# A change to a kernel

A Trainium2 kernel in Tile for eight cores. Each change is traced through the code before it is run; then its result is given, and at the end why.

## The inputs

From the reference program:

~~~python
D_MODEL = 1024
BATCH = 1
SEQ = 512
DEPTH = 2
CHUNK = 64
Q_BLOCK = 128
N_MIXERS = 2
N_CONV_LAYERS = (DEPTH + 1) // 2
N_ATTN_LAYERS = DEPTH // 2
CONV_WIDTH = 31
N_HEADS = 8
HEAD_DIM = D_MODEL // N_HEADS // 2
V_DIM = 2 * HEAD_DIM
N_GROUPS = 4
EXPERTS_PER_GROUP = 8
N_EXPERTS = N_GROUPS * EXPERTS_PER_GROUP
TOP_K = 2
D_EXPERT = D_MODEL // 2
ROW_BLOCK = 256
EPS = 1e-6
kernel_name = "hybrid_conv_diffattn_hmoe"
_drawn_inputs = setup_float32
def setup_float32(seed: int = 0) -> dict:
    key = jax.random.key(0)
    ks = iter(jax.random.split(key, 32))
    f32 = jnp.float32
    def nrm(shape, scale):
        return jax.random.normal(next(ks), shape, f32) * scale
    def gain(shape):
        return 1.0 + nrm(shape, 0.02)
    D, NC, NA = D_MODEL, N_CONV_LAYERS, N_ATTN_LAYERS
    return {
        "x": nrm((BATCH, SEQ, D), 1.0),
        "norm1_g": gain((DEPTH, D)),
        "norm2_g": gain((DEPTH, D)),
        "conv_w_in": nrm((NC, D, 2 * D), D ** -0.5),
        "conv_b_in": nrm((NC, 2 * D), 0.02),
        "conv_dw": nrm((NC, CONV_WIDTH, D), CONV_WIDTH ** -0.5),
        "conv_dw_b": nrm((NC, D), 0.02),
        "conv_ln_g": gain((NC, D)),
        "conv_ln_b": nrm((NC, D), 0.02),
        "conv_w_out": nrm((NC, D, D), D ** -0.5),
        "conv_b_out": nrm((NC, D), 0.02),
        "attn_w_qkv": nrm((NA, D, 3 * D), D ** -0.5),
        "attn_q_g": gain((NA, HEAD_DIM)),
        "attn_k_g": gain((NA, HEAD_DIM)),
        "attn_lq1": nrm((NA, HEAD_DIM), 0.1),
        "attn_lk1": nrm((NA, HEAD_DIM), 0.1),
        "attn_lq2": nrm((NA, HEAD_DIM), 0.1),
        "attn_lk2": nrm((NA, HEAD_DIM), 0.1),
        "attn_subln_g": gain((NA, V_DIM)),
        "attn_w_o": nrm((NA, D, D), D ** -0.5),
        "moe_w_grp": nrm((DEPTH, D, N_GROUPS), D ** -0.5),
        "moe_b_grp": nrm((DEPTH, N_GROUPS), 0.01),
        "moe_w_exp": nrm((DEPTH, D, N_EXPERTS), D ** -0.5),
        "moe_b_exp": nrm((DEPTH, N_EXPERTS), 0.01),
        "moe_w1": nrm((DEPTH, N_EXPERTS, D, D_EXPERT), D ** -0.5),
        "moe_w3": nrm((DEPTH, N_EXPERTS, D, D_EXPERT), D ** -0.5),
        "moe_w2": nrm((DEPTH, N_EXPERTS, D_EXPERT, D), D_EXPERT ** -0.5),
    }
def setup_float32(seed=0):
    import zlib
    import numpy as np
    out = dict(_drawn_inputs(seed))
    spreads = {}
    factors = {'attn_q_g': 4.045,
     'attn_k_g': 3.078,
     'attn_lq1': 5.234,
     'attn_subln_g': 2.832,
     'moe_b_grp': 8.0,
     'moe_b_exp': 3.95}
    for name, (base, spread) in spreads.items():
        noise = np.random.default_rng([zlib.crc32(name.encode()), seed]).standard_normal(out[name].shape)
        drawn = base * np.exp(spread * noise) if base else spread * noise
        out[name] = __import__('jax').numpy.asarray(drawn.astype(out[name].dtype))
    for name, factor in factors.items():
        out[name] = (out[name] * factor).astype(out[name].dtype)
    return out
def setup_inputs():
    return {k: jnp.asarray(v).astype(jnp.bfloat16) for k, v in setup_float32(0).items()}
~~~

## The kernel

This version passes the check below. Parts that the changes do not touch are left out, as marked.

~~~python
import math
import concourse.bass as bass
import concourse.tile as tile
from concourse import mybir
from concourse.kernels.custom_comms.mesh import (
    tile_mesh_allgather_device,
    tile_mesh_alltoall_device,
)
F32 = mybir.dt.float32
BF = mybir.dt.bfloat16
FH = mybir.dt.float16
I32 = mybir.dt.int32
AF = mybir.ActivationFunctionType
OP = mybir.AluOpType
AX = mybir.AxisListType
E8 = ("core_a", "core_b", "hbm")
GROUPS = [list(range(8))]
EPS = 1e-6
LAM_INIT = 0.8 - 0.6 * math.exp(-0.3)
ENGINES = [getattr(mybir.EngineType, n) for n in ("Pool", "Activation", "PE", "DVE", "SP")]
CW = 31
NDVE = 7
CAP = 64
D = 1024
K8 = 8
def input_shard_spec():
    return {
        "moe_w1": (None, E8, None, None),
        "moe_w3": (None, E8, None, None),
        "moe_w2": (None, E8, None, None),
        "conv_dw": (None, None, E8),
        "conv_dw_b": (None, E8),
    }
SET_EXP = "natural_log_exp_and_others"
SET_SILU = "silu_and_others"
SET_SIG = "sigmoid_and_others"
class Act:
    def __init__(self, tc):
        self.tc, self.nc = tc, tc.nc
        self.since, self.pre = [], None
    def _order(self, a, b):
        self.tc.add_manual_dep(
            a.ins,
            b.ins.name,
            mybir.DependencyInfo(mybir.DependencyClass.NoSync, mybir.DependencyReason.DATA),
            reason="activation table",
        )
    def table(self, name):
        i = self.nc.scalar.preload_act_table_set(name)
        for p in self.since + ([self.pre] if self.pre is not None else []):
            self._order(i, p)
        self.since, self.pre = [], i
    def fence(self):
        self.since, self.pre = [], None
    def _add(self, i):
        if self.pre is not None:
            self._order(i, self.pre)
        self.since.append(i)
        return i
    def activation(self, *a, **k):
        return self._add(self.nc.scalar.activation(*a, **k))
    def copy(self, *a, **k):
        return self._add(self.nc.scalar.copy(*a, **k))
class Kern:
    def __init__(self, tc, ins, outs):
        self.tc, self.nc, self.ins, self.out = tc, tc.nc, ins, outs[0]
        self.act = Act(tc)
        self.wq = []
    def ps(self, shape, dt=F32, name="p"):
        return self.psA.tile(shape, dt, tag="p", name=name)
    def pss(self, shape, dt=F32, name="s"):
        return self.psB.tile(shape, dt, tag="s", bufs=1, name=name)
    def rstd(self, out, ss, n):
        nc = self.nc
        lt = self.tmp.tile(list(out.shape), F32, tag="lnt%d" % out.free_size(), name="lnt")
        self.act.activation(lt[:], ss, AF.Ln, bias=self.eps[: out.shape[0], :], scale=1.0 / n)
        self.act.activation(out, lt[:], AF.Exp, scale=-0.5)
    def warm(self, src, n, after=None):
        for i in range(n):
            m = self.nc.tensor.matmul(self.wps[:, 0 : src.free_size()], self.ones128[:], src, start=True, stop=True)
            if after is not None:
                self.order(m, after)
    def order(self, a, b):
        self.tc.add_manual_dep(
            a.ins,
            b.ins.name,
            mybir.DependencyInfo(mybir.DependencyClass.NoSync, mybir.DependencyReason.DATA),
            reason="order",
        )
    def build(self):
        tc, nc, ins = self.tc, self.nc, self.ins
        from contextlib import ExitStack
        with ExitStack() as st:
            P = lambda name, bufs: st.enter_context(tc.sbuf_pool(name=name, bufs=bufs))
# ... lines 95 to 100 left out
            self.wps = self.psB.tile([128, 512], F32, tag="warm", name="wps")
# ... lines 102 to 106 left out
    def setup(self):
        tc, nc, ins = self.tc, self.nc, self.ins
        c = self.const
        scr = self.wpool.tile([128, 12288], BF, tag="w", name="scr")
# ... lines 111 to 113 left out
        sa = self.big.tile([128, 4096], BF, tag="a8", bufs=1, name="sa")
        sb = self.big.tile([128, 4096], BF, tag="b8", bufs=1, name="sb")
# ... lines 116 to 122 left out
        self.junk = self.big.tile([128, 2, D], BF, tag="xg", name="junk")
        for t in range(4):
            nc.sync.dma_start(out=self.x_all[:, t, :], in_=ins["x"][0, t * 128 : (t + 1) * 128, :])
        pid = nc.sync.partition_id()
        self.pid = pid
        def ident(dt, name):
            t = c.tile([128, 128], dt, name=name)
            nc.gpsimd.memset(t[:], 1.0)
            nc.gpsimd.affine_select(
                out=t[:], in_=t[:], compare_op=OP.is_equal, fill=0.0, base=0, pattern=[[-1, 128]], channel_multiplier=1
            )
            return t
        self.ones128 = c.tile([128, 128], BF, name="ones128")
        nc.vector.memset(self.ones128[:], 1.0 / 128)
        self.zero = c.tile([128, 512], BF, name="zero")
# ... lines 138 to 140 left out
        rows = self.rows = c.tile([128, 128], BF, name="rows")
        rowb = self.rowb = c.tile([128, 128], BF, name="rowb")
        nc.vector.memset(rows[:], 0.0)
        nc.vector.memset(rowb[:], 0.0)
        r = lambda ap: ap.rearrange("(k p) -> k p", p=128)
        g = nc.gpsimd
        a = nc.scalar
        a.dma_start(out=rows[0:8, :], in_=r(ins["norm1_g"][0, :]))
        a.dma_start(out=rows[26:57, :], in_=ins["conv_dw"][0, :, :])
        a.dma_start(out=rows[57:58, :], in_=ins["conv_dw_b"][0:1, :])
        nc.sync.dma_start(out=rowb[24:25, :], in_=ins["conv_b_in"][0:1, bass.ds(pid * 128, 128)])
        nc.sync.dma_start(out=rowb[25:26, :], in_=ins["conv_b_in"][0:1, bass.ds(pid * 128 + 1024, 128)])
        self.id_f = ident(F32, "id_f")
        g.dma_start(out=rowb[8:16, :], in_=r(ins["conv_ln_g"][0, :]))
        g.dma_start(out=rowb[16:24, :], in_=r(ins["conv_ln_b"][0, :]))
        for i in range(2):
            g.dma_start(out=rowb[58:59, i * 64 : i * 64 + 64], in_=ins["attn_q_g"][0:1, :])
            g.dma_start(out=rowb[59:60, i * 64 : i * 64 + 64], in_=ins["attn_k_g"][0:1, :])
        g.dma_start(out=rowb[60:61, :], in_=ins["attn_subln_g"][0:1, :])
        for l in range(2):
            g.dma_start(out=rowb[64 + 8 * l : 72 + 8 * l, :], in_=r(ins["norm2_g"][l, :]))
        self.w_in = self.big.tile([128, K8, 256], BF, tag="Y", name="w_in")
        wv = ins["conv_w_in"][0].rearrange("(k p) n -> p k n", p=128)
        pida = nc.scalar.partition_id()
        nc.scalar.dma_start(out=self.w_in[:, :, 128:256], in_=wv[:, :, bass.ds(pida * 128 + 1024, 128)])
        nc.scalar.dma_start(out=self.w_in[:, :, 0:128], in_=wv[:, :, bass.ds(pida * 128, 128)])
        self.xo = c.tile([128, 512], BF, name="xo")
        for h in range(2):
            nc.sync.dma_start(
                out=self.xo[h * 64 : h * 64 + 64, :],
                in_=ins["x"][0, bass.ds(pid * 64, 64), h * 512 : h * 512 + 512],
            )
        self.w_out = self.big.tile([128, K8, D], BF, tag="wo", name="w_out")
        for k in range(K8):
            self.wload(self.w_out[:, k, :], ins["conv_w_out"][0, k * 128 : k * 128 + 128, :])
        def bc(vec, name, dma=nc.gpsimd.dma_start):
            t = c.tile([128, 512], BF, name=name)
            for h in range(2):
                dma(
                    out=t[h * 64 : h * 64 + 64, :],
                    in_=vec[:, h * 512 : h * 512 + 512].to_broadcast([64, 512]),
                )
            return t
        self.b_out = bc(ins["conv_b_out"][0:1, :], "b_out")
        self.g2 = [bc(ins["norm2_g"][0:1, :], "g2_0"), None]
        self.wr, self.br = [None, None], [None, None]
        def router(l, dma=nc.gpsimd.dma_start):
            w = self.tmp.tile([128, K8, 64], BF, tag=("hTo", "sqq")[l], bufs=l + 1, name="wr%d" % l)[:, :, 0:36]
            dma(out=w[:, :, 0:4], in_=ins["moe_w_grp"][l].rearrange("(k p) n -> p k n", p=128))
            dma(out=w[:, :, 4:36], in_=ins["moe_w_exp"][l].rearrange("(k p) n -> p k n", p=128))
            b = c.tile([128, 36], BF, name="br%d" % l)
            dma(out=b[:, 0:4], in_=ins["moe_b_grp"][l : l + 1, :].to_broadcast([128, 4]))
            dma(out=b[:, 4:36], in_=ins["moe_b_exp"][l : l + 1, :].to_broadcast([128, 32]))
            self.br[l] = b
            self.wr[l] = w
        router(0)
        def late(after):
            def dma(**k):
                i = nc.gpsimd.dma_start(**k)
                tc.add_manual_dep(
                    i.ins,
                    after.ins.name,
                    mybir.DependencyInfo(mybir.DependencyClass.Sync, mybir.DependencyReason.DATA),
                    reason="quiet time",
                )
            self.g1 = bc(ins["norm1_g"][1:2, :], "g1", dma)
            self.lv = c.tile([128, 4, 64], BF, name="lv")
            for i, n in enumerate(["attn_lq1", "attn_lk1", "attn_lq2", "attn_lk2"]):
                dma(out=self.lv[:, i, :], in_=ins[n][0:1, :].to_broadcast([128, 64]))
            router(1, dma)
            self.g2[1] = bc(ins["norm2_g"][1:2, :], "g2_1", dma)
            self.router_gain(1)
        self.late = late
        self.wqkv = c.tile([128, K8, 384], BF, name="wqkv")
        self.eps = c.tile([128, 1], F32, name="eps")
        nc.vector.memset(self.eps[:], EPS)
        self.mean_w = c.tile([128, 128], BF, name="mean_w")
        nc.vector.memset(self.mean_w[:], 1.0 / 1024)
        self.id_h = ident(FH, "id_h")
        self.ones_f = c.tile([128, 128], F32, name="ones_f")
        nc.vector.memset(self.ones_f[:], 1.0)
        self.msq_w = c.tile([128, 128], BF, name="msq_w")
        nc.vector.memset(self.msq_w[:], 0.25)
        self.pair = c.tile([128, 128], F32, name="pair")
        idf = self.id_f
        nc.vector.tensor_copy(self.pair[:], idf[:])
        nc.vector.tensor_copy(self.pair[0:64, 64:128], idf[0:64, 0:64])
        nc.vector.tensor_copy(self.pair[64:128, 0:64], idf[64:128, 64:128])
        self.E = c.tile([128, 64], BF, name="E")
        for p0 in (0, 64):
            nc.vector.tensor_copy(self.E[p0 : p0 + 64, :], idf[p0 : p0 + 64, p0 : p0 + 64])
        self.U = c.tile([128, 128], BF, name="U")
        self.ones0 = c.tile([128, 128], BF, name="ones0")
        nc.gpsimd.memset(self.U[:], 1.0)
        for h in range(2):
            s = self.U[:, h * 64 : h * 64 + 64]
            nc.gpsimd.affine_select(
                out=s, in_=s, compare_op=OP.is_ge, fill=0.0, base=-1, pattern=[[1, 64]], channel_multiplier=-1
            )
        nc.vector.memset(self.ones0[0:64, :], 1.0)
        nc.vector.memset(self.ones0[64:128, :], 0.0)
        self.blk64 = c.tile([128, 128], BF, name="blk64")
        nc.vector.memset(self.blk64[:], 0.0)
        for i in range(2):
            nc.vector.memset(self.blk64[i * 64 : i * 64 + 64, i * 64 : i * 64 + 64], 1.0 / 64)
        self.iota1 = c.tile([128, CAP], FH, name="iota1")
        nc.gpsimd.iota(self.iota1[:], [[1, CAP]], base=1, channel_multiplier=0, allow_small_or_imprecise_dtypes=True)
        self.mL = c.tile([128, 128], BF, name="mL")
        self.mR = c.tile([128, 64], BF, name="mR")
        nc.gpsimd.memset(self.mL[:], 0.0)
        for c0 in range(2):
            nc.gpsimd.memset(self.mL[c0 * 64 : c0 * 64 + 1, 0:64], 1.0)
        nc.gpsimd.memset(self.mR[:], -1e30)
    def wload(self, out, in_, after=None):
        i = self.nc.sync.dma_start(out=out, in_=in_)
        if after is not None:
            self.tc.add_manual_dep(
                i.ins,
                after.ins.name,
                mybir.DependencyInfo(mybir.DependencyClass.Sync, mybir.DependencyReason.DATA),
                reason="exchange first",
            )
        elif len(self.wq) >= 4:
            self.tc.add_manual_dep(
                i.ins,
                self.wq[-4].ins.name,
                mybir.DependencyInfo(mybir.DependencyClass.Sync, mybir.DependencyReason.DATA),
                reason="weights in flight",
            )
        self.wq.append(i)
    def load_experts(self, l):
        ins = self.ins
        res = []
        for e in range(4):
            w = self.wpool.tile([128, 12288], BF, tag="w", name="w%d%d" % (l, e))
# ... lines 276 to 279 left out
        def chunks():
            for e in range(4):
                for wt, n, step in zip(res[e], ("moe_w1", "moe_w3", "moe_w2"), (2, 2, 1)):
                    src = ins[n][l, e].rearrange("(k p) f -> p k f", p=128)
                    for k in range(0, wt.shape[1], step):
                        after = yield
                        self.wload(wt[:, k : k + step, :], src[:, k : k + step, :], after)
# ... lines 287 to 289 left out
    def issue(self, it, n, after=None):
        left = 4
        for _ in range(n):
            try:
                it.send(after)
            except StopIteration:
                return
            left -= 1
            if left == 0:
                after = None
    def conv(self):
        tc, nc, ins = self.tc, self.nc, self.ins
        c, tmp = self.const, self.tmp
        self.act.table(SET_EXP)
        xT = self.xT
        for t in range(4):
            tp = self.ps([128, 8, 128], BF, name="tpx")
            for k in range(K8):
                nc.tensor.transpose(tp[:, k, :], self.x_all[:, t, k * 128 : k * 128 + 128], self.id_bf[:])
            nc.vector.tensor_copy(xT[:, :, t * 128 : t * 128 + 128], tp[:])
        tp = self.pss([128, 128], BF, name="tp")
        lastt = nc.tensor.transpose(tp[:], self.rows[:], self.id_bf[:])
        cols = self.cols = c.tile([128, 128], F32, name="cols")
# ... lines 313 to 319 left out
        NPE = CW - NDVE
        tap2 = c.tile([128, 2, NPE, 2], BF, name="tap2")
        nc.vector.tensor_copy(tap2[:], tq[:, :, 26 + NDVE : 26 + CW].unsqueeze(3).to_broadcast([128, 2, NPE, 2]))
        whi, wlo = self.wg[:, 0], self.wg[:, 1]
        for k in range(K8):
            self.whi_last = self.act.activation(
                whi[:, k, :], self.w_in[:, k, :], AF.Copy, scale=self.c_g1[:, k : k + 1]
# ... lines 327 to 330 left out
        ss = c.tile([128, 4], F32, name="ssx")
        rs = c.tile([128, 4], F32, name="rsx")
        for t in range(4):
            i = self.act.activation(self.junk[:, t % 2, :], self.x_all[:, t, :], AF.Square, accum_out=ss[:, t : t + 1])
            if t == 3:
                self.order(i, self.whi_last)
        self.rstd(rs[:], ss[:], D)
        pa = self.ps([128, 512], name="pa")
        pg = self.ps([128, 512], name="pg")
        mains = ((pg, slice(128, 256)), (pa, slice(0, 128)))
        for p, cs in mains:
            for k in range(K8):
                if p is pg and k == 6:
                    prs = self.ps([128, 512], name="prs")
                    rr4 = tmp.tile([128, 4, 128], F32, tag="f512", bufs=4, name="rr4")
# ... lines 346 to 355 left out
        self.dg = self.big.tile([128, 2 * NPE, 64], BF, tag="pp", name="dg")
# ... lines 357 to 361 left out
        )
        self.order(dgi, lastw)
        tp = self.pss([128, 128], BF, name="tpb")
        nc.tensor.transpose(tp[:], self.rowb[:], self.id_bf[:])
        colb = c.tile([128, 128], F32, name="colb")
# ... lines 367 to 369 left out
        self.qg = c.tile([128, 1], F32, name="qg")
        nc.vector.tensor_scalar(self.qg[:], colb[:, 58:59], 0.125, None, op0=OP.mult)
        self.kg = colb[:, 59:60]
        self.sg = c.tile([128, 1], F32, name="sg")
        nc.vector.tensor_scalar(self.sg[:], colb[:, 60:61], 1.0 - LAM_INIT, None, op0=OP.mult)
        rsb = tmp.tile([128, 512], F32, tag="f512", bufs=4, name="rsb")
        self.act.copy(rsb[:], prs[:])
        self.act.table(SET_SIG)
        self.warm(self.zero[:], 7, lastp)
        gv = tmp.tile([128, 512], F32, tag="f512", bufs=4, name="gv")
        av = tmp.tile([128, 512], F32, tag="f512", bufs=4, name="av")
        sg = tmp.tile([128, 512], F32, tag="f512", bufs=4, name="sg")
        self.W0, self.it0 = self.load_experts(0)
        self.issue(self.it0, 14)
        PAD = CW - 1
        u32 = self.u32
        uA, uB = self.uhi, self.ulo
        for u in (u32, uA, uB):
            nc.vector.memset(u[:, 0:PAD], 0.0)
        for q in range(2):
            sl = slice(q * 256, q * 256 + 256)
            su = slice(PAD + q * 256, PAD + q * 256 + 256)
            nc.vector.tensor_tensor(gv[:, sl], pg[:, sl], rsb[:, sl], op=OP.mult)
            self.act.activation(sg[:, sl], gv[:, sl], AF.Sigmoid, bias=colb[:, 25:26])
        for q in range(2):
            sl = slice(q * 256, q * 256 + 256)
            su = slice(PAD + q * 256, PAD + q * 256 + 256)
            nc.vector.tensor_tensor(av[:, sl], pa[:, sl], rsb[:, sl], op=OP.mult)
            nc.vector.scalar_tensor_tensor(
                u32[:, su], av[:, sl], colb[:, 24:25], sg[:, sl], op0=OP.add, op1=OP.mult
            )
            lo, hi = slice(0, 64), slice(64, 128)
            self.act.copy(uA[lo, su], u32[lo, su])
            self.act.copy(uB[hi, su], u32[hi, su])
            nc.vector.tensor_tensor(uA[hi, su], u32[lo, su], uA[lo, su], op=OP.subtract)
            lastb = nc.gpsimd.tensor_tensor(uB[lo, su], u32[hi, su], uB[hi, su], op=OP.subtract)
        self.colb = colb
        self.order(self.router_gain(0), lastb)
        acc = tmp.tile([128, 512], F32, tag="f512", bufs=4, name="acc")
        nc.vector.tensor_scalar(
            acc[:], u32[:, 0:512], self.cols[:, 26:27], self.cols[:, 57:58], op0=OP.mult, op1=OP.add
        )
        for j in range(1, NDVE):
            self.last_tap = nc.vector.scalar_tensor_tensor(
                acc[:], u32[:, j : j + 512], self.cols[:, 26 + j : 27 + j], acc[:], op0=OP.mult, op1=OP.add
            )
        vs, vr = self.vs, self.vr
        for ch in range(2):
            pc = self.ps([128, 256], name="pc%d" % ch)
            for j in range(NDVE, CW):
                for hh, u in enumerate((uA, uB)):
                    nc.tensor.matmul(
                        pc[hh * 64 : hh * 64 + 64, :],
                        self.dg[:, hh * NPE + j - NDVE, :],
                        u[:, j + ch * 256 : j + ch * 256 + 256],
                        start=j == NDVE,
                        stop=j == CW - 1,
                        skip_group_check=True,
                    )
            cs = slice(ch * 256, ch * 256 + 256)
            nc.vector.tensor_tensor(vs[:].rearrange("p s t -> p (s t)")[:, cs], pc[:], acc[:, cs], op=OP.add)
        tile_mesh_alltoall_device(tc, vr[:], vs[:], replica_groups=GROUPS)
        self.act.table(SET_EXP)
        vh, sq = self.vh, self.sq
        i = nc.vector.tensor_copy(vh[:], vr[:])
        self.issue(self.it0, 13, i)
        self.act.activation(sq[:], vr[:], AF.Square, scale=1.0 / 16)
        pm = self.pss([128, 64], name="pm")
        pq = self.ps([128, 64], name="pq")
        for k in range(8):
# ... lines 440 to 443 left out
        mean = tmp.tile([128, 64], F32, tag="mean", bufs=1, name="mean")
        nm2 = tmp.tile([128, 64], F32, tag="nm2", bufs=1, name="nm2")
        var = tmp.tile([128, 64], F32, tag="var", bufs=1, name="var")
        rl = tmp.tile([128, 64], F32, tag="rl", bufs=1, name="rl")
        nc.vector.tensor_copy(mean[:], pm[:])
        nc.vector.scalar_tensor_tensor(nm2[:], mean[:], -1.0, mean[:], op0=OP.mult, op1=OP.mult)
        nc.vector.tensor_tensor(var[:], pq[:], nm2[:], op=OP.add)
        lt = tmp.tile([128, 64], F32, tag="lt64", bufs=1, name="lt64")
        lv = nc.vector.tensor_scalar(var[:], var[:], 0.0, EPS, op0=OP.max, op1=OP.add)
        self.act.activation(lt[:], var[:], AF.Ln)
        self.act.activation(rl[:], lt[:], AF.Exp, scale=-0.5)
        self.act.table(SET_SILU)
        z = tmp.tile([128, 8, 64], F32, tag="f512", bufs=4, name="z")
        zi = nc.vector.tensor_tensor(z[:], vr[:], mean[:].unsqueeze(1).to_broadcast([128, 8, 64]), op=OP.subtract)
        self.order(zi, lv)
        s32 = tmp.tile([128, 8, 64], F32, tag="f512", bufs=4, name="s32")
        shi, slo = self.shi, self.slo
        py = self.ps([128, 512], name="py")
        for k in range(8):
            nc.vector.scalar_tensor_tensor(
                z[:, k, :], z[:, k, :], self.c_lng[:, k : k + 1], rl[:], op0=OP.mult, op1=OP.mult
            )
            self.act.activation(s32[:, k, :], z[:, k, :], AF.Silu, bias=self.c_lnb[:, k : k + 1])
        for k in range(0, 8, 2):
            sl = slice(k, k + 2)
            nc.vector.tensor_copy(shi[:, sl, :], s32[:, sl, :])
            nc.vector.tensor_tensor(slo[:, sl, :], s32[:, sl, :], shi[:, sl, :], op=OP.subtract)
        self.act.table(SET_EXP)
        self.proj(py, [shi, slo], self.w_out)
        xb = tmp.tile([128, 512], F32, tag="f512", bufs=4, name="xb")
        nc.gpsimd.tensor_tensor(xb[:], self.xo[:], self.b_out[:], op=OP.add)
        self.xr = c.tile([128, 512], F32, name="xr")
        for i in range(2):
            cs = slice(i * 256, i * 256 + 256)
            nc.vector.tensor_tensor(self.xr[:, cs], py[:, cs], xb[:, cs], op=OP.add)
    def router_gain(self, l):
        w = self.const.tile([128, K8, 36], F32, name="wrg%d" % l)
        i = self.nc.gpsimd.tensor_tensor(
            w[:],
            self.wr[l],
            self.colb[:, 64 + 8 * l : 72 + 8 * l].unsqueeze(2).to_broadcast([128, K8, 36]),
            op=OP.mult,
        )
        self.wr[l] = w
        return i
    def proj(self, py, parts, w):
        nc = self.nc
        n, first = len(parts), None
        for k in range(8):
            for i, s in enumerate(parts):
                for h in range(2):
                    m = nc.tensor.matmul(
                        py[h * 64 : h * 64 + 64, :],
                        s[:, k, :],
                        w[:, k, h * 512 : h * 512 + 512],
                        start=k == 0 and i == 0,
                        stop=k == 7 and i == n - 1,
                        skip_group_check=True,
                    )
                    first = first or m
        return first
    def norm_own(self, g, name):
        nc, tmp = self.nc, self.tmp
        ss = tmp.tile([128, 2], F32, tag="ss1", name="ss1")
        junk = tmp.tile([128, 512], BF, tag="junk5", bufs=1, name="junk5")
        pt = self.pss([128, 1], name="pt")
        for i in range(2):
            cs = slice(i * 256, i * 256 + 256)
            self.act.activation(junk[:, cs], self.xr[:, cs], AF.Square, accum_out=ss[:, i : i + 1])
        for i in range(2):
            nc.tensor.matmul(pt[:], self.pair[:], ss[:, i : i + 1], start=i == 0, stop=i == 1)
        rs = tmp.tile([128, 1], F32, tag="rs1", name="rs1")
        self.rstd(rs[:], pt[:], D)
        h = tmp.tile([128, 512], FH, tag="hown", bufs=1, name=name)
        def half(i):
            cs = slice(i * 256, i * 256 + 256)
            return nc.vector.scalar_tensor_tensor(h[:, cs], self.xr[:, cs], rs[:], g[:, cs], op0=OP.mult, op1=OP.mult)
        return h, rs, half
    def logits(self, l):
        nc, tmp = self.nc, self.tmp
        pl = self.ps([128, 36], name="pl")
        hd = tmp.tile([128, 8, 64], F32, tag="hd", bufs=1, name="hd")
        for j2 in range(2):
# ... lines 527 to 530 left out
            for d in range(2):
                ot, it = hd[:, d * 4 + j2 * 2 : d * 4 + j2 * 2 + 2, :], tp[:, :, d * 64 : d * 64 + 64]
                nc.vector.tensor_copy(ot, it)
        ks = (0, 1, 4, 5, 2, 3, 6, 7)
        for k in ks:
            for d in range(2):
                nc.tensor.matmul(
                    pl[d * 64 : d * 64 + 64, :],
                    hd[:, k, :],
                    self.wr[l][:, k, :],
                    start=k == ks[0],
                    stop=k == ks[-1],
# ... lines 543 to 545 left out
    def route(self, l, pl, rs):
        nc, tmp = self.nc, self.tmp
        T = lambda n, w=1: tmp.tile([128, w], F32, tag=n, name=n, bufs=1)
# ... lines 549 to 582 left out
    def onehot(self, pos2, n, name, tag="pp"):
        nc = self.nc
        P = (self.big if tag == "pp" else self.tmp).tile([128, n, CAP], FH, tag=tag, name="P" + name)
        step = n // 2
        for i in range(0, n, step):
            self.last_eq = nc.vector.tensor_tensor(
                P[:, i : i + step, :].rearrange("p n (a b) -> p n a b", b=2),
                pos2[:, i : i + step, :].unsqueeze(2).to_broadcast([128, step, CAP // 2, 2]),
                self.iota1[:].rearrange("p (a b) -> p a b", b=2).unsqueeze(1).to_broadcast([128, step, CAP // 2, 2]),
                op=OP.is_equal,
            )
        return P
    def moe(self, l):
        tc, nc, ins = self.tc, self.nc, self.ins
        c, tmp = self.const, self.tmp
# ... lines 598 to 603 left out
        hall = self.big.tile([128, 8, 512], FH, tag="a8", bufs=1, name="hall")
        def send(i):
            cs = slice(i * 256, i * 256 + 256)
            tile_mesh_allgather_device(
                tc, hall[:, :, cs], h[:, cs], "R p f -> S p R f", replica_groups=GROUPS, stream="hall%d" % i
            )
# ... lines 610 to 613 left out
        gr = tmp.tile([128, 8, 4], F32, tag="gr", bufs=1, name="gr")
        tile_mesh_alltoall_device(tc, gr[:], gates[:].rearrange("p (s e) -> p s e", s=8), replica_groups=GROUPS, stream="gates")
        self.order(half(1), self.last_gate)
        send(1)
        self.act.table(SET_SILU)
        m = tmp.tile([128, 8, 4], BF, tag="m", bufs=1, name="m")
# ... lines 620 to 627 left out
        posm = tmp.tile([128, 32], F32, tag="posm", bufs=1, name="posm")
        pos2 = tmp.tile([128, 32, 2], FH, tag="pos2", bufs=1, name="pos2")
# ... lines 630 to 633 left out
        P = self.onehot(pos2, 32, "m")
        gate = self.last_eq
        grh = tmp.tile([64, 8, 4], FH, tag="grh", bufs=1, name="grh")
        nc.vector.tensor_copy(grh[:], gr[0:64, :, :])
        pn = self.pss([128, 4], name="pn")
        for r in range(8):
            nc.tensor.matmul(pn[:], self.ones0[:], m[:, r, :], start=r == 0, stop=r == 7)
        cf = tmp.tile([1, 12], F32, tag="cf", bufs=1, name="cf")
        ci = tmp.tile([1, 5], I32, tag="ci", bufs=1, name="ci")
        cmpj = tmp.tile([1, 4, 7], F32, tag="cmpj", bufs=1, name="cmpj")
        thr = self.thr
        nc.vector.tensor_tensor(
            cmpj[:], pn[0:1, :].unsqueeze(2).to_broadcast([1, 4, 7]), thr[:].unsqueeze(1).to_broadcast([1, 4, 7]), op=OP.is_gt
        )
        nc.vector.reduce_sum(cf[:, 0:4], cmpj[:], axis=AX.X)
        nc.vector.reduce_sum(cf[:, 5:6], cf[:, 0:4], axis=AX.X)
        nc.vector.tensor_scalar(cf[:, 6:7], cf[:, 5:6], 1.0, 5.0, op0=OP.is_gt, op1=OP.mult)
        nc.vector.scalar_tensor_tensor(
            cf[:, 8:12], cf[:, 0:4], 1.0, self.iota1[0:1, 0:4], op0=OP.mult, op1=OP.mult, accum_out=cf[:, 7:8]
        )
        nc.vector.tensor_scalar(cf[:, 4:5], cf[:, 7:8], cf[:, 6:7], 5.0, op0=OP.max, op1=OP.min)
        nc.vector.tensor_copy(ci[:], cf[:, 0:5])
        P4 = P[:].rearrange("p (r e) c -> p r (e c)", e=4)
        xg = self.big.tile([128, 8, 4, CAP], FH, tag="xg", name="xg")
        self.gather(hall, P4, 4, xg)
        if l == 0:
            wq = ins["attn_w_qkv"][0].rearrange("(k p) n -> p k n", p=128)
            for a in range(3):
                self.wload(
                    self.wqkv[:, :, a * 128 : a * 128 + 128],
                    wq[:, :, bass.ds(self.pid * 128 + a * 1024, 128)],
                    after=gate if a == 0 else None,
                )
            self.w_o = self.big.tile([128, K8, D], BF, tag="wo", name="w_o")
            for k in range(K8):
                self.wload(self.w_o[:, k, :], ins["attn_w_o"][0, k * 128 : k * 128 + 128, :])
        GT = self.big.tile([128, 2, 8, 64], FH, tag="GT", name="GT")
        gsl = tmp.tile([128, 2], F32, tag="gsl", bufs=1, name="gsl")
        Y = self.big.tile([128, 2, D], BF, tag="Y", name="Y")
        part = self.big.tile([128, 8, 512], BF, tag="b8", bufs=1, name="part")
        def enter(ep):
            return [self.ffn_in(W[e], lambda k, e=e: xg[:, k, e, :]) for e in (2 * ep, 2 * ep + 1)]
        def leave(ep, hid):
            pair = lambda r: P4[0:64, r, ep * 128 : ep * 128 + 128]
            tp = self.ps([128, 8, 64], FH, name="tpg")
            gps = self.pss([128, 4], name="gps")
            for r in range(8):
                nc.tensor.transpose(tp[:, r, :], pair(r), self.id_h[0:64, 0:64])
                nc.tensor.matmul(
                    gps[:], pair(r), grh[:, r, :], start=r == 0, stop=r == 7, skip_group_check=True
                )
            nc.vector.tensor_copy(GT[:, ep, :, :], tp[:])
            for i in range(2):
                sl = slice(i * 64, i * 64 + 64)
                nc.vector.tensor_copy(gsl[sl, ep : ep + 1], gps[sl, 2 * ep + i : 2 * ep + i + 1])
            yp = [self.ps([128, 512], name="yp%d" % h2) for h2 in range(2)]
            for f in range(4):
                for h2 in range(2):
                    for i in range(2):
                        nc.tensor.matmul(
                            yp[h2][i * 64 : i * 64 + 64, :],
                            hid[i][:, f, :],
                            W[2 * ep + i][2][:, f, h2 * 512 : h2 * 512 + 512],
                            start=f == 0,
                            stop=f == 3,
                            skip_group_check=True,
                        )
            g1 = gsl[:, ep : ep + 1]
            nc.vector.tensor_scalar(Y[:, ep, 0:512], yp[0][:], g1, None, op0=OP.mult)
            self.act.activation(Y[:, ep, 512:1024], yp[1][:], AF.Copy, scale=g1)
        leave(0, enter(0))
        case = nc.values_load(ci[0:1, 4:5], min_val=0, max_val=5)
        self.act.fence()
        for arm in tc.Switch(case, 6):
            hid = enter(1)
            extra = None
            if 1 <= arm <= 4:
                xr = self.extra_in(W, arm - 1, posm, hall)
            leave(1, hid)
            if 1 <= arm <= 4:
                extra = self.extra_out(W, arm - 1, grh, *xr)
            self.combine(GT, Y, extra, part)
            if arm == 5:
                for e in range(4):
                    nv = nc.values_load(ci[0:1, e : e + 1], min_val=0, max_val=7)
                    with tc.For_i(0, nv, 1) as _:
                        extra = self.extra_out(W, e, grh, *self.extra_in(W, e, posm, hall))
                        self.combine(None, None, extra, part)
        self.act.fence()
        if l == 0:
            one = tmp.tile([1, 1], F32, tag="one", bufs=1, name="one")
            self.quiet = self.act.copy(one[:], part[0:1, 0, 0:1])
            self.act.table(SET_EXP)
        recv = self.big.tile([128, 8, 512], BF, tag="a8", bufs=1, name="recv")
        nh = 2
        w = 512 // nh
        for c0 in range(nh):
            cs = slice(c0 * w, c0 * w + w)
            tile_mesh_alltoall_device(
                tc, recv[:, :, cs], part[:, :, cs], replica_groups=GROUPS, stream="sum%d" % c0
            )
        if l == 0:
            self.late(self.quiet)
        for c0 in range(nh):
            cs = slice(c0 * w, c0 * w + w)
            if l == 1:
                for q in range(2):
                    pr = self.ps([128, 128], name="pr")
                    for r in range(8):
                        m = nc.tensor.matmul(
                            pr[:],
                            self.id_bf[:],
                            recv[:, r, c0 * w + q * 128 : c0 * w + q * 128 + 128],
                            start=r == 0,
                            stop=r == 7,
                        )
                        if r == 0 and c0 + q:
                            self.order(m, last)
                    last = m
                    self.finish(2 * c0 + q, pr[:])
                continue
            pr = self.ps([128, w], name="pr")
            for r in range(8):
                nc.tensor.matmul(pr[:], self.id_bf[:], recv[:, r, cs], start=r == 0, stop=r == 7)
            if l == 0:
                i = nc.vector.tensor_tensor(self.xr[:, cs], self.xr[:, cs], pr[:], op=OP.add)
                if c0 == 1:
                    self.W1, self.it1 = self.load_experts(1)
                    self.issue(self.it1, 3, i)
                    self.warm(recv[:, 7, :], 2)
    def gather(self, hall, P, ne, xg):
        nc = self.nc
        n = ne * CAP
        for j in range(4):
            pgs = [self.ps([128, n], name="pgt%d" % h2) for h2 in range(2)]
# ... lines 769 to 778 left out
            nc.vector.tensor_copy(xg[:, j, :, :].rearrange("p e c -> p (e c)"), pgs[0][:])
            self.act.copy(xg[:, 4 + j, :, :].rearrange("p e c -> p (e c)"), pgs[1][:])
    def ffn_in(self, We, xk):
        nc, tmp = self.nc, self.tmp
# ... lines 783 to 795 left out
        sl = tmp.tile([128, 4, CAP], F32, tag="sl", name="sl")
        self.act.activation(sl[:], pf[:, 0, :, :], AF.Silu)
        hid = tmp.tile([128, 4, CAP], BF, tag="hid", bufs=4, name="hid")
        nc.vector.tensor_tensor(hid[:], sl[:], pf[:, 1, :, :], op=OP.mult)
        return hid
    def extra_in(self, W, e, posm, hall):
        nc, tmp = self.nc, self.tmp
        pe = posm[:].rearrange("p (r e) -> p r e", e=4)[:, :, e]
        nc.vector.tensor_scalar(pe, pe, -float(CAP), None, op0=OP.add)
        pos2 = tmp.tile([128, 8, 2], FH, tag="posx", bufs=1, name="posx")
        nc.vector.tensor_copy(pos2[:], pe.unsqueeze(2).to_broadcast([128, 8, 2]))
        P = self.onehot(pos2, 8, "x", "p0")
        xg = tmp.tile([128, 8, 1, CAP], FH, tag="p1", name="xgx")
        self.gather(hall, P, 1, xg)
        hid = self.ffn_in(W[e], lambda k: xg[:, k, 0, :])
        return P, hid
    def extra_out(self, W, e, grh, P, hid):
        nc, tmp = self.nc, self.tmp
        GT = tmp.tile([128, 8, 64], FH, tag="aT", name="GTx")
# ... lines 815 to 824 left out
        g1 = tmp.tile([128, 1], F32, tag="gslx", bufs=1, name="gslx")
        nc.vector.tensor_copy(g1[:], gps[:])
        Y = tmp.tile([128, 512], BF, tag="sqq", name="Yx")
# ... lines 828 to 840 left out
        return GT, Y
    def combine(self, GT, Y, extra, part):
        nc = self.nc
        ops = []
# ... lines 845 to 850 left out
        for s in range(8):
            po = self.ps([128, 512], name="po")
            for i, (g, y) in enumerate(ops):
                st = dict(start=i == 0, stop=i == len(ops) - 1, skip_group_check=True)
                if g is None:
                    nc.tensor.matmul(po[:], self.id_bf[:], part[:, s, :], **st)
                    continue
                for h2 in range(2):
# ... lines 859 to 864 left out
            if s in (1, 3, 6, 7):
                self.act.copy(part[:, s, :], po[:])
            else:
                nc.vector.tensor_copy(part[:, s, :], po[:])
    def attn(self):
        tc, nc, ins = self.tc, self.nc, self.ins
        c, tmp = self.const, self.tmp
        T = lambda n, w=1: tmp.tile([128, w], F32, tag=n, name=n)
        lp = tmp.tile([128, 64], F32, tag="lp", name="lp")
        ls = T("ls", 2)
        for i in range(2):
            i2 = nc.vector.scalar_tensor_tensor(
                lp[:], self.lv[:, 2 * i, :], 1.0, self.lv[:, 2 * i + 1, :], op0=OP.mult, op1=OP.mult, accum_out=ls[:, i : i + 1]
            )
            self.order(i2, self.last_tap)
        le = T("le", 2)
        self.act.activation(le[:], ls[:], AF.Exp)
# ... lines 882 to 885 left out
        hT = tmp.tile([128, 4, 128], FH, tag="hTo", bufs=1, name="hTo")
        hTa = self.big.tile([128, 8, 4, 2, 64], FH, tag="a8", bufs=1, name="hTa")
# ... lines 888 to 904 left out
        qT = c.tile([128, 512], FH, name="qT")
        kT = c.tile([128, 512], FH, name="kT")
        v = c.tile([128, 4, 128], FH, name="v")
        pk = self.ps([128, 512], name="pk")
        pq = self.ps([128, 512], name="pq")
        sk = tmp.tile([128, 512], BF, tag="sqq", name="sk")
        sq = tmp.tile([128, 512], BF, tag="sqq", name="sq")
        pv = self.ps([128, 4, 128], name="pv")
        early, late = (0, 1, 4, 5), (2, 3, 6, 7)
        def mm(p, a, k):
            return nc.tensor.matmul(
                p[:],
                self.wqkv[:, k, a * 128 : a * 128 + 128],
                hTa[:, :, k % 4, k // 4, :],
                start=k == 0,
                stop=k == 7,
                skip_group_check=True,
            )
        def values(t):
            for k in range(8):
                for i in range(2):
                    m = nc.tensor.matmul(
                        pv[i * 64 : i * 64 + 64, t, :],
                        hTa[:, 2 * t + i, k % 4, k // 4, :],
                        self.wqkv[:, k, 256:384],
                        start=k == 0,
                        stop=k == 7,
                        skip_group_check=True,
                    )
            return m
        def norm(p, sqs, dst, g, cs, after=None):
            n = cs.stop - cs.start
            pss = self.ps([128, n], name="pssq")
            m = nc.tensor.matmul(pss[:], self.blk64[:], sqs[:, cs], start=True, stop=True)
            if after is not None:
                self.order(m, after)
            rq = tmp.tile([128, n], F32, tag="f512", bufs=4, name="rq")
            self.act.activation(rq[:], pss[:], AF.Ln, bias=self.eps[:])
            self.act.activation(rq[:], rq[:], AF.Exp, scale=-0.5)
            nc.vector.scalar_tensor_tensor(dst[:, cs], p[:, cs], g, rq[:], op0=OP.mult, op1=OP.mult)
        firsts = []
        for ks in (early, late):
            for p, a in ((pk, 1), (pq, 0)):
                for k in ks:
# ... lines 949 to 963 left out
        osend = self.big.tile([128, 8, 64], FH, tag="os", name="osend")
        def scores(b):
            n = 128 * (b + 1)
            pr = []
            for cc in range(2):
                sl = slice(cc * 64, cc * 64 + 64)
                psc = self.ps([128, n], name="psc%d" % cc)
                nc.tensor.matmul(
                    psc[:], qT[sl, b * 128 : b * 128 + 128], kT[sl, 0:n], start=True, stop=False, skip_group_check=True
                )
                nc.tensor.matmul(
                    psc[:, n - 64 : n], self.mL[sl, :], self.mR[sl, :], start=False, stop=True, skip_group_check=True
                )
                nm = T("anm%d" % cc)
                nc.vector.reduce_max(nm[:], psc[:], axis=AX.X, negate=True)
                p = tmp.tile([128, 512], FH, tag="p%d" % cc, name="p%d" % cc)
                rsum = T("rsum%d" % cc)
                self.act.activation(p[:, 0:n], psc[:], AF.Exp, bias=nm[:], accum_out=rsum[:])
                pr.append((p, rsum))
            return pr
        def mix(b, pr):
            dws = []
            for cc, (p, rsum) in enumerate(pr):
                w = T("w%d" % cc)
                nc.vector.reciprocal(w[:], rsum[:])
                dw = tmp.tile([128, 128], FH, tag="dw%d" % cc, name="dw%d" % cc)
# ... lines 990 to 992 left out
                    nc.vector.tensor_scalar(dw[:], self.id_h[:], w[:], nlam[:], op0=OP.mult, op1=OP.mult)
                dws.append(dw)
            ta = self.ps([128, 4, 128], name="ta")
            for i in range(b + 1):
                for cc in range(2):
                    nc.tensor.matmul(
                        ta[:, i, :],
                        pr[cc][0][:, i * 128 : i * 128 + 128],
                        dws[cc][:],
                        start=cc == 0,
                        stop=cc == 1,
                        skip_group_check=True,
                    )
            aT = tmp.tile([128, 4, 128], FH, tag="aT", name="aT")
            h = (b + 1) // 2
            if h:
                nc.vector.tensor_copy(aT[:, 0:h, :], ta[:, 0:h, :])
            self.act.copy(aT[:, h : b + 1, :], ta[:, h : b + 1, :])
            return aT
        def av(b, aT):
            po = self.ps([128, 128], name="poa")
            for i in range(b + 1):
                nc.tensor.matmul(po[:], v[:, i, :], aT[:, i, :], start=i == 0, stop=i == b)
            return po
        def subln(b, po):
            so = tmp.tile([128, 128], BF, tag="so", name="so")
            self.act.activation(so[:], po[:], AF.Square)
            pso = self.pss([128, 128], name="pso")
            nc.tensor.matmul(pso[:], self.ones128[:], so[:], start=True, stop=True)
            ro = tmp.tile([128, 128], F32, tag="ro", name="ro")
            self.act.activation(ro[:], pso[:], AF.Ln, bias=self.eps[:])
            self.act.activation(ro[:], ro[:], AF.Exp, scale=-0.5)
            nc.vector.scalar_tensor_tensor(
                osend[:, 2 * b : 2 * b + 2, :].rearrange("p s t -> p (s t)"), po[:], self.sg[:], ro[:], op0=OP.mult, op1=OP.mult
            )
        s3 = scores(3)
        s2 = scores(2)
        nc.vector.tensor_copy(v[:], pv[:])
        a3 = mix(3, s3)
        s1 = scores(1)
        o3 = av(3, a3)
        a2 = mix(2, s2)
        s0 = scores(0)
        subln(3, o3)
        o2 = av(2, a2)
        a1 = mix(1, s1)
        subln(2, o2)
        o1 = av(1, a1)
        a0 = mix(0, s0)
        subln(1, o1)
        o0 = av(0, a0)
        subln(0, o0)
        orecv = self.big.tile([128, 8, 64], FH, tag="or", name="orecv")
        tile_mesh_alltoall_device(tc, orecv[:], osend[:], replica_groups=GROUPS)
        self.warm(osend[:].rearrange("p s t -> p (s t)"), 2)
        py = self.ps([128, 512], name="pyo")
        self.issue(self.it1, 6, self.proj(py, [orecv], self.w_o))
        for i in range(2):
            cs = slice(i * 256, i * 256 + 256)
            nc.vector.tensor_tensor(self.xr[:, cs], self.xr[:, cs], py[:, cs], op=OP.add)
    def finish(self, q, pr):
        tc, nc = self.tc, self.nc
        cs = slice(q * 128, q * 128 + 128)
        xo = self.tmp.tile([128, 128], BF, tag="xout", bufs=4, name="xout%d" % q)
        nc.vector.tensor_tensor(xo[:], self.xr[:, cs], pr, op=OP.add)
        if q == 0:
            self.xa = self.big.tile([128, 2, 8, 256], BF, tag="wo", name="xa")
        hs = slice(q // 2 * 256, q // 2 * 256 + 256)
        xa = self.xa[:, q // 2]
        tile_mesh_allgather_device(
            tc,
            xa[:, :, q % 2 * 128 : q % 2 * 128 + 128],
            xo[:],
            "R p f -> S p R f",
            replica_groups=GROUPS,
            stream="out%d" % q,
        )
        if q % 2:
            ov = self.out[0].rearrange("(r t) (h f) -> h t r f", t=64, h=2)
            for h in range(2):
                (nc.sync, nc.scalar)[h].dma_start(out=ov[h][:, :, hs], in_=xa[h * 64 : h * 64 + 64, :, :])
def kernel(tc: tile.TileContext, ins: dict, outs: list) -> None:
    nc = tc.nc
    k = Kern(tc, ins, outs)
    with tc.sbuf_pool(name="thr", bufs=1) as tp:
        k.thr = tp.tile([1, 7], F32, name="thr")
        nc.gpsimd.iota(k.thr[:], [[CAP, 7]], base=CAP, channel_multiplier=0, allow_small_or_imprecise_dtypes=True)
        k.build()
~~~

## The check

Each version is built for the chip and then run in the instruction-level simulator with its race detector on. The run must end, and the outputs must be finite and agree with the reference within bounds. A version can fail by a data race, a semaphore race, a deadlock, NaN or inf, wrong values, a read of memory that it has not written, or a refusal by the build. The simulator fills memory that was never written with NaN and refuses most reads of bytes that still belong to an earlier tile. Tile gives a tile its slot at its first write; tiles of one tag take their slots in the order in which the code first writes them, while other ready work may be reordered; a deadlock over slots is found when the kernel is built. The race detector takes semaphore waits and drains, with what follows from them, as order. Queue order serves between TensorE's matmuls and transposes, except in the row-tile case below; on another engine it does not order a compute instruction's write after an earlier compute instruction's read, whatever the distance. It also counts as data races, when nothing orders them, two engines on one PSUM bank and 32-partition quadrant, reads included; two matmuls from different row tiles of one tiling mode into one bank and quadrant; and two Pool instructions in which different Q7 cores both read or both write the same 16 partitions, the cores being counted from each operand's start partition. A wait on an engine's compute instruction covers its earlier compute instructions. Most reads of SBUF or PSUM bytes last written under another tensor's name are refused, padding included.

## Change 1, to the kernel above

~~~diff
--- before.py
+++ after.py
@@ -185,7 +185,7 @@
         self.g2 = [bc(ins["norm2_g"][0:1, :], "g2_0"), None]
         self.wr, self.br = [None, None], [None, None]
         def router(l, dma=nc.gpsimd.dma_start):
-            w = self.tmp.tile([128, K8, 64], BF, tag=("hTo", "sqq")[l], bufs=l + 1, name="wr%d" % l)[:, :, 0:36]
+            w = self.tmp.tile([128, K8, (64, 128)[l]], BF, tag=("hTo", "hd")[l], bufs=1, name="wr%d" % l)[:, :, 0:36]
             dma(out=w[:, :, 0:4], in_=ins["moe_w_grp"][l].rearrange("(k p) n -> p k n", p=128))
             dma(out=w[:, :, 4:36], in_=ins["moe_w_exp"][l].rearrange("(k p) n -> p k n", p=128))
             b = c.tile([128, 36], BF, name="br%d" % l)
@@ -196,7 +196,7 @@
         router(0)
         def late(after):
             def dma(**k):
-                i = nc.gpsimd.dma_start(**k)
+                i = nc.sync.dma_start(**k)
                 tc.add_manual_dep(
                     i.ins,
                     after.ins.name,
@@ -209,7 +209,6 @@
                 dma(out=self.lv[:, i, :], in_=ins[n][0:1, :].to_broadcast([128, 64]))
             router(1, dma)
             self.g2[1] = bc(ins["norm2_g"][1:2, :], "g2_1", dma)
-            self.router_gain(1)
         self.late = late
         self.wqkv = c.tile([128, K8, 384], BF, name="wqkv")
         self.eps = c.tile([128, 1], F32, name="eps")
@@ -404,7 +403,7 @@
             nc.vector.tensor_tensor(uA[hi, su], u32[lo, su], uA[lo, su], op=OP.subtract)
             lastb = nc.gpsimd.tensor_tensor(uB[lo, su], u32[hi, su], uB[hi, su], op=OP.subtract)
         self.colb = colb
-        self.order(self.router_gain(0), lastb)
+        self.order(self.router_gain(0, nc.gpsimd), lastb)
         acc = tmp.tile([128, 512], F32, tag="f512", bufs=4, name="acc")
         nc.vector.tensor_scalar(
             acc[:], u32[:, 0:512], self.cols[:, 26:27], self.cols[:, 57:58], op0=OP.mult, op1=OP.add
@@ -476,9 +475,9 @@
         for i in range(2):
             cs = slice(i * 256, i * 256 + 256)
             nc.vector.tensor_tensor(self.xr[:, cs], py[:, cs], xb[:, cs], op=OP.add)
-    def router_gain(self, l):
+    def router_gain(self, l, eng):
         w = self.const.tile([128, K8, 36], F32, name="wrg%d" % l)
-        i = self.nc.gpsimd.tensor_tensor(
+        i = eng.tensor_tensor(
             w[:],
             self.wr[l],
             self.colb[:, 64 + 8 * l : 72 + 8 * l].unsqueeze(2).to_broadcast([128, K8, 36]),
@@ -667,6 +666,7 @@
             self.w_o = self.big.tile([128, K8, D], BF, tag="wo", name="w_o")
             for k in range(K8):
                 self.wload(self.w_o[:, k, :], ins["attn_w_o"][0, k * 128 : k * 128 + 128, :])
+            self.late(self.wq[-1])
         GT = self.big.tile([128, 2, 8, 64], FH, tag="GT", name="GT")
         gsl = tmp.tile([128, 2], F32, tag="gsl", bufs=1, name="gsl")
         Y = self.big.tile([128, 2, D], BF, tag="Y", name="Y")
@@ -722,7 +722,7 @@
         self.act.fence()
         if l == 0:
             one = tmp.tile([1, 1], F32, tag="one", bufs=1, name="one")
-            self.quiet = self.act.copy(one[:], part[0:1, 0, 0:1])
+            self.act.copy(one[:], part[0:1, 0, 0:1])
             self.act.table(SET_EXP)
         recv = self.big.tile([128, 8, 512], BF, tag="a8", bufs=1, name="recv")
         nh = 2
@@ -732,8 +732,6 @@
             tile_mesh_alltoall_device(
                 tc, recv[:, :, cs], part[:, :, cs], replica_groups=GROUPS, stream="sum%d" % c0
             )
-        if l == 0:
-            self.late(self.quiet)
         for c0 in range(nh):
             cs = slice(c0 * w, c0 * w + w)
             if l == 1:
@@ -1022,7 +1020,7 @@
             ro = tmp.tile([128, 128], F32, tag="ro", name="ro")
             self.act.activation(ro[:], pso[:], AF.Ln, bias=self.eps[:])
             self.act.activation(ro[:], ro[:], AF.Exp, scale=-0.5)
-            nc.vector.scalar_tensor_tensor(
+            self.last_o = nc.vector.scalar_tensor_tensor(
                 osend[:, 2 * b : 2 * b + 2, :].rearrange("p s t -> p (s t)"), po[:], self.sg[:], ro[:], op0=OP.mult, op1=OP.mult
             )
         s3 = scores(3)
@@ -1042,6 +1040,7 @@
         subln(1, o1)
         o0 = av(0, a0)
         subln(0, o0)
+        self.order(self.router_gain(1, nc.vector), self.last_o)
         orecv = self.big.tile([128, 8, 64], FH, tag="or", name="orecv")
         tile_mesh_alltoall_device(tc, orecv[:], osend[:], replica_groups=GROUPS)
         self.warm(osend[:].rearrange("p s t -> p (s t)"), 2)
~~~

### Trace

1. The hunks, in order.
 - `router`: the tile for l=1 goes from tag "sqq", `bufs` 2, `[128,8,64]` BF to tag "hd", `bufs` 1, `[128,8,128]` BF. For l=0 tag "hTo", `bufs` 1, `[128,8,64]` is as it was.
 - `late`: `nc.gpsimd.dma_start` becomes `nc.sync.dma_start`.
 - `late`: `self.router_gain(1)` goes.
 - `conv`: passes `nc.gpsimd` to `router_gain(0, ...)`.
 - `router_gain`: takes `eng`; output const tile `wrg%d`.
 - `moe`: `self.late(self.wq[-1])` at l=0, behind the `w_o` loads.
 - `moe`: `self.quiet` no longer kept; the copy into `one` stays.
 - `moe`: the old `late(self.quiet)` behind the "sum" exchanges goes.
 - `subln`: keeps `self.last_o`.
 - `attn`: `self.router_gain(1, nc.vector)` behind `subln(0, o0)`, ordered behind `last_o`.

2. Sizes and index ranges of the router tile. `hd` in `logits` is `[128, 8, 64]` F32, so 8·64·4 = 2048 bytes. The new `wr1` is 8·128·2 = 2048 bytes. The slot keeps its size. The view is `[:, :, 0:36]`, rows 256 bytes apart. The two DMAs write columns 0:4 and 4:36, all 36, for each of 8 k. `router_gain` reads exactly that view, so columns 36:128, which nobody writes, are not touched.

3. Who holds the single "hd" slot, and in which order? Code order of first writes on that tag in the printed lines: `hd` in `logits(0)` (the routing of layer 0 must precede `P = self.onehot(...)`), then `wr1` in `late`, called after `self.gather(hall, P4, 4, xg)`, then `hd` in `logits(1)`.
 - `hd`(0) is last read by the matmuls of `logits(0)`, all earlier in the code than `late`; nothing they need comes from `late`. The slot frees, and the DMA waits for that PE release.
 - `wr1` is last read by `router_gain(1)` at the end of `attn`.
 - `hd`(1) takes the slot after that, in `moe(1)`.
 Could something between hold or want the slot and close a cycle? Inside the Switch, `extra_in` uses "posx", "p0", "p1" and `extra_out` uses "aT", "gslx", "sqq". `attn` shows "lp", "ls", "le", "hTo", "sqq", "f512", "anm0/1", "p0/1", "rsum0/1", "w0/1", "dw0/1", "aT", "so", "ro". None is "hd". Parts of `extra_out`, `ffn_in` and of the start of `attn` are left out; the printed lines show no further user.

4. What `router_gain(1)` needs, so that `wr1` is really released: `wr1` (DMA on SP), `colb[:, 72:80]`, and `last_o`. `last_o` after `subln(0, o0)` is the write of `osend[:, 0:2, :]`, the last of the four `subln` calls in code order 3, 2, 1, 0. It depends on q, k, v and scores, none of which waits for `wr1` or `wrg1`. So no cycle: `wrg1` is wanted only by `logits(1)`.

5. Is the write of `hd`(1) on VectorE ordered behind the read of `wr1` on VectorE, since queue order does not serve there? The slot passes by a release that depends on all accessors, which the framework turns into waits. There is also a chain: `ot` copies read `tp`, a PE transpose result of layer-1 data, and that data rests on `self.xr` written by VectorE after `py` of the attention exchange. The transposes wait on a VectorE instruction; a wait covers earlier ones on that engine. The line that fills `tp` is left out, so the release is what carries this; it is the same mechanism that passes "f512" from `acc` to later tiles.

6. The "sqq" tag without `wr1`. Its remaining users are `Yx` in an arm and `sk`, `sq`. Each is `[128,512]` BF or 1024 bytes, equal to the old `wr1` (8·64·2 = 1024), so the slot size stays. They use the pool's default count, whose line in `build` is left out. With two slots nothing changes; with one, would `sq` hang behind `sk`? `sk` is read by the `blk64` matmul of `norm`, which also serves its own chain, so the printed lines give no certain hang. The explicit `bufs=1` on dozens of tiles of the same pool argues for a default above one.

7. The DMAs on SP. Twelve of them: g1 two, lv four, router four, g2 two. Every tile is BF and every input is BF, so no cast is asked for. The Trainium skill, in its DMA page, ties only cast and accumulate to the GpSimd path, and allows a source that repeats (a broadcast); destinations name each element once. Descriptor count for `moe_w_exp`: 128·8 runs of 64 bytes over 16 engines, 64 each, far under the 65,535 limit. Broadcast `br` runs: 128. `dma(out=..., in_=...)` is always called by keyword, so `**k` fits `bc`, `router` and the `lv` loop alike.

8. The new dependency. `self.wq[-1]` at that place is the load of `w_o[:, 7, :]`, because the loop over `range(K8)` has just appended 8 entries. `wload` returns nothing but appends the instruction itself, so `after.ins.name` exists. The dependency is Sync, of the form that `wload` makes with `self.wq[-4]`. Does the SP queue stall for ever? `w_o` k=7 waits for k=3, back to the three `wqkv` loads, whose first waits for `gate`, an earlier VectorE instruction; the "wo" slot waits for the projection that read `w_out`, in `conv`. All are upstream of this point and none needs `late`. The wait ends.

9. First readers of the moved data. `g1`, `lv`: `attn`, after `moe(0)`. `br1`, `g2[1]`: `moe(1)`. `late` now runs earlier in the code than before, so every reader still comes later. The bytes: `g1`, `lv`, `br1`, `g2_1` are const tiles with names of their own, so writing them earlier overwrites nothing. `self.wr[1]` is the raw view until `router_gain(1)` rebinds it to `wrg1`; the only printed readers are `router_gain` and `logits`, and `logits(1)` is traced after `attn`, so it gets the F32 tile.

10. Transfers in flight over `tc.Switch`. The consumers lie after it and wait for the full DMA completion; `w_o` and `wqkv`, loaded at the same place, are also consumed only in `attn`. With `lv` present sooner, could the lambda work run early and upset an activation table? `le` goes through `self.act.activation`, so it is ordered behind `self.pre`, which is the `SET_EXP` load traced after the Switch. Closed by `_add`.

11. The new VectorE instruction. Inputs `wr1` (BF) and `colb` (F32), both SBUF from partition 0, output SBUF from partition 0: the quadrant hazard named in the Trainium skill's VectorE page needs two inputs in different quadrants. Shape: `[128,8]` unsqueezed to `[128,8,36]`, matching. `colb` columns 72:80 come from `rowb[72:80]`, written in `setup` for l=1. `colb` itself is written in lines partly left out, but layer 0 reads columns 64:72 and the old `router_gain(1)` read 72:80 of it. Its predecessor, the last `osend` write, shares no bytes; `wrg1` is read by PE in `logits(1)` through a tracked dependency.

12. The removed pieces. `self.quiet` has no other printed reader. `one` is still written from `part` and still sits in `act.since`, so the `SET_EXP` load stays behind it. For l=0 the Pool instruction keeps its order: `eng` and `lastb` are both GpSimd, as `order` (NoSync) needs.

13. Weighing. No certain or possible failure was found in the printed lines. The riskiest new access is the DMA of `wr1` into the "hd" slot and its handover to `hd`(1); it is closed by `self.order(self.router_gain(1, nc.vector), self.last_o)`, whose read ends the borrowing before `logits(1)` and depends on nothing that waits for the slot. What remains open is an unseen use of "hd" in the left-out lines. The forecast is that the version passes.

Verdict before the run: it passes the check (chance of passing: 85 in 100).

### Result

The version passed the check.

## Why change 1 passed

A near version deadlocked:

~~~text
concourse.bass_interp.DeadlockException: Deadlock detected!
Tile recv_4473 (needed by I-4476, InstRemoteDMABroadcastHostgenTriggerAnt from custom_comms/mesh.py::135) is waiting for a slot of tag 'a8' of pool 'big' (bufs=1); all of that tag's slots are held by hall_690.
Tile Yx_1740 (needed by I-1139, BassTileSwitchBlock from kernel.py::707) is waiting for a slot of tag 'sqq' of pool 'tmp' (bufs=2); only 1 of that tag's slots is held (by wr1_933), but this control-flow block can't start until as many are free as its body uses.
If the tiles on a line above must be live at the same time, raise bufs= for their tag or give some of them another tag.
[cut]
~~~

From that version to this one:

~~~diff
--- before.py
+++ after.py
@@ -186,5 +186,5 @@
         self.wr, self.br = [None, None], [None, None]
         def router(l, dma=nc.gpsimd.dma_start):
-            w = self.tmp.tile([128, K8, 64], BF, tag=("hTo", "sqq")[l], bufs=l + 1, name="wr%d" % l)[:, :, 0:36]
+            w = self.tmp.tile([128, K8, (64, 128)[l]], BF, tag=("hTo", "hd")[l], bufs=1, name="wr%d" % l)[:, :, 0:36]
             dma(out=w[:, :, 0:4], in_=ins["moe_w_grp"][l].rearrange("(k p) n -> p k n", p=128))
             dma(out=w[:, :, 4:36], in_=ins["moe_w_exp"][l].rearrange("(k p) n -> p k n", p=128))
~~~

The risky move is `self.late(self.wq[-1])`, now called ahead of `for arm in tc.Switch(case, 6):`. The router tile of layer 1 is therefore first written before the Switch and released only by `self.order(self.router_gain(1, nc.vector), self.last_o)` at the end of `attn`, so it holds its slot right across the Switch.

The near version left that tile on "sqq" with `bufs=l + 1`, two slots. Its message states the deciding rule: the control-flow block "can't start until as many are free as its body uses". `wr1_933` held one of the two slots, the block needed more than the one left (`Yx` is the body's printed "sqq" tile), and `wr1` is freed only after the Switch. The first line of the message, `recv_4473` waiting for `hall_690` on 'a8', fits as a consequence: `extra_in` in the arms still gathers from `hall`.

The line that prevents this is `tag=("hTo", "hd")[l], bufs=1`. The printed arm code uses no "hd" tile, `hd` of `logits(0)` is already done, and `hd` of `logits(1)` comes after the read in `router_gain(1)`. At 8·128·2 = 2048 bytes the new tile equals `hd`'s 8·64·4. In the kernel before the change, `late` was called after the Switch, so "sqq" served there.

On a chip. No chip run of this version is shown, and a pass in the simulator leaves that open.

The trace in hindsight. The forecast was right. Step 3 decided it: it listed tags of `extra_in` and `extra_out` in the arms, "sqq" among them, and found no "hd". It treated the slot as a matter of order between tiles and never stated that this Switch needs its body's "sqq" slots free at entry, so why "sqq" had to be left was missed; step 6 asked only about `sk` and `sq`.

Step 6 guessed the default count of the pool; the message gives `bufs=2` for 'sqq' in the near version, where the tile itself carried `bufs=l + 1`. Steps 3 and 5 rested on lines left out of `extra_out`, `ffn_in` and `logits`. The pass settles that no unseen arm line wants "hd" in a way that blocks.

To carry over. When a tile's first write moves ahead of a Switch while its last read stays behind it, check that its tag still leaves free, at entry, every slot that the arms' bodies use of that tag, apart from those that tiles used in the bodies already hold (as `hall` holds 'a8' here).
